# A change to a kernel

A Trainium2 kernel in Tile. Each change is traced through the code before it is run; then its result is given, and at the end why.

## The inputs

From the reference program:

~~~python
D_MODEL = 1024
BATCH = 1
SEQ = 256
DEPTH = 2
GRID_W = 64
CTX_LEN = 256
HEAD_DIM = 64
MIX_HEADS = D_MODEL // HEAD_DIM
A_Q_HEADS = MIX_HEADS // 2
A_KV_HEADS = A_Q_HEADS // 4
B_Q_HEADS = MIX_HEADS - A_Q_HEADS
B_KV_HEADS = B_Q_HEADS // 4
WINDOW = 128
BLOCK = 128
NA_ROWS = 8
NA_COLS = 16
NA_QCOLS = 16
NA_KCOLS = NA_QCOLS + NA_COLS
C_HEADS = D_MODEL // (2 * HEAD_DIM)
C_V_DIM = 2 * HEAD_DIM
D_FF = 4 * D_MODEL
ROPE_THETA = 10000.0
EPS = 1e-6
A_QW = A_Q_HEADS * HEAD_DIM
A_KVW = A_KV_HEADS * HEAD_DIM
B_QW = B_Q_HEADS * HEAD_DIM
B_KVW = B_KV_HEADS * HEAD_DIM
EVEN_WIDTHS = (A_QW, A_KVW, A_KVW, B_QW, B_KVW, B_KVW)
EVEN_IN = A_QW + 2 * A_KVW + B_QW + 2 * B_KVW
EVEN_OUT = A_QW + B_QW
C_QKW = C_HEADS * 2 * HEAD_DIM
C_VW = C_HEADS * C_V_DIM
ODD_IN = 2 * C_QKW + C_VW
A_HEADS = 6
A_NOPE = 64
A_ROPE = 32
A_V = 64
Q_LORA = 768
KV_LORA = 256
B_HEADS = 6
DILATED_PATTERNS = ((128, 1), (512, 4), (2048, 16))
C_HEADS_2 = 4
IDX_HEADS = 8
IDX_DIM = 64
def setup_inputs(seed=0):
    out = dict(first_inputs(seed))
    for name, value in second_inputs(seed + 1).items():
        if name != "x":
            out[name + "_2"] = value
    return out
def setup_inputs(seed=0):
    import zlib
    import numpy as np
    out = dict(_drawn_inputs(seed))
    spreads = {}
    factors = {'norm1_g': 5.11,
     'a_sink': 8.0,
     'b_rpb': 8.0,
     'lam_q1': 8.0,
     'lam_k1': 3.142,
     'lam_q2': 3.138,
     'subln_g': 6.192,
     'b_ada_2': 5.642,
     'q_norm_g_2': 8.0,
     'kv_norm_g_2': 8.0}
    for name, (base, spread) in spreads.items():
        noise = np.random.default_rng([zlib.crc32(name.encode()), seed]).standard_normal(out[name].shape)
        drawn = base * np.exp(spread * noise) if base else spread * noise
        out[name] = jnp.asarray(drawn.astype(out[name].dtype))
    for name, factor in factors.items():
        out[name] = (out[name] * factor).astype(out[name].dtype)
    return out
~~~

## The kernel

This version passes the check below. Parts that the changes do not touch are left out, as marked.

~~~python
import contextlib
import math
import numpy as np
import concourse.bass as bass
import concourse.tile as tile
from concourse import mybir
F32 = mybir.dt.float32
F32R = mybir.dt.float32r
I32 = mybir.dt.int32
AF = mybir.ActivationFunctionType
OP = mybir.AluOpType
AX = mybir.AxisListType
PSUM = bass.MemoryType.PSUM
# ... lines 14 to 19 left out
PACK = {}
# ... lines 21 to 63 left out
    for q0, c0, n in ((0, 0, 128), (128, 128, 256)):
# ... lines 65 to 77 left out
    def add(key, w, r0, nk, c0, nc_):
        plan.append((key, [(w[r0:r0 + 128 * nk, c0:c0 + nc_], 0, nc_)], nk, nc_))
    def group(key, w, c0, n=256):
# ... lines 81 to 96 left out
        for c0 in (0, 256):
            add("l0in", w, r0, 4, c0, 256)
    for c0 in (512, 768, 1024, 1280):
# ... lines 100 to 137 left out
        for hh in range(2):
# ... lines 139 to 149 left out
class Weights:
# ... lines 151 to 153 left out
        self.raws, self.ahead, self.bufs = raws, ahead, bufs
# ... lines 155 to 189 left out
    def get(self, key):
        i = self.i
        assert self.plan[i][0].startswith(key), (self.plan[i][0], key)
        end = len(self.plan)
        while self.i_split < min(end, i + 1 + self.ahead):
            while self.i_dma < min(end, self.i_split + self.raws):
                self._dma()
            self._split()
        self.i += 1
        return self.parts.pop(i)
def cols(c, n=128):
    return slice(n * c, n * c + n)
class Weave:
    def __init__(self):
        self.t, self.streams = 0.0, []
        self.done, self.free = {}, {}
    def spent(self, dur, key=None):
        self.t += dur
        if key is not None:
            self.done[key] = self.t
    def after(self, *keys):
        if any(k not in self.done for k, _ in keys):
            return None
        return max([0.0] + [self.done[k] + d for k, d in keys])
    def add(self, gen, first=False):
        s = [gen, next(gen, None)]
        if s[1] is not None:
            self.streams.insert(0, s) if first else self.streams.append(s)
# ... lines 218 to 235 left out
class Net:
    def __init__(self, nc, tc, A, out, pools):
        self.nc, self.tc, self.A, self.out = nc, tc, A, out
        self.sb, self.ps = pools
# ... lines 240 to 242 left out
    def k4(self, shape, dt=F32, name="k4"):
        return self.sb.tile(shape, dt, name=name, tag="K4", bufs=24)
# ... lines 245 to 251 left out
    def const(self, shape, dt=F32, name="c"):
        return self.sb.tile(shape, dt, name=name, tag=name, bufs=1)
# ... lines 254 to 262 left out
    def e(self, shape=(128, 512), dt=F32):
        return self.sb.tile(list(shape), dt, name="e", tag="e", bufs=6)
    def sm(self, shape, dt=F32):
        return self.sb.tile(list(shape), dt, name="sm", tag="sm", bufs=48)
    def psum(self, tag, shape=(128, 512)):
        bufs = {"mm": 4, "s": 2, "pt": 1, "om": 1}[tag]
        return self.ps.tile(list(shape), F32, name=tag, tag=tag, bufs=bufs)
    def mm3(self, ps, w, x, start, stop, skip=False):
        mm = self.nc.tensor.matmul
        mm(ps, w[0], x[0], start=start, stop=False, skip_group_check=skip)
        mm(ps, w[0], x[1], start=False, stop=False, skip_group_check=skip)
        mm(ps, w[1], x[0], start=False, stop=stop, skip_group_check=skip)
    def rsqrt(self, ss, n, scale, eps, pool=False):
# ... lines 276 to 281 left out
        V = self.nc.vector
# ... lines 283 to 287 left out
        for _ in range(3):
# ... lines 289 to 303 left out
    def after(self, dst, dep):
        self.nc.gpsimd.tensor_copy(dst[0:1, 0:1], dep[0:1, 0:1])
    def split(self, hi, lo, t, sh=None, lo_eng=None):
        nc = self.nc
        hf = hi.bitcast(F32)
        if sh is None:
            nc.scalar.copy(hi, t)
            return (lo_eng or nc.vector).tensor_tensor(lo, t, hf, op=OP.subtract)
        self.hi_op = nc.scalar.activation(hi, t, AF.Identity, bias=sh)
        return nc.vector.scalar_tensor_tensor(lo, t, sh, hf, op0=OP.add, op1=OP.subtract)
    def setup(self):
        nc, A = self.nc, self.A
        V = nc.vector
        self.ident = self.small(128)
# ... lines 318 to 333 left out
        def turn(t, name):
            p = self.psum("om")
            nc.tensor.transpose(p[:, :128], t, self.ident)
            t = self.small(128)
            V.tensor_copy(t, p[:, :128])
            return t
        v0 = rows(("c", "c_ctx", "c_2"))
        self.xin = []
        for nm in ("x", "ctx"):
# ... lines 343 to 352 left out
        th = self.sm([128, 24])
        nc.scalar.activation(th, vc[:, :24], AF.Tanh, scale=0.5)
        V.scalar_tensor_tensor(th, th, 1.0, vc[:, :24], op0=OP.add, op1=OP.mult)
        self.sc = self.small(24)
        V.tensor_scalar(self.sc, th, 0.5, None, op0=OP.mult)
# ... lines 358 to 375 left out
    def consts1(self, i, dep):
        names = (("perm", "cos", "sin"), ("maska", "maskb"), ("causal", "cos2", "sin2"))[i]
        c0, n = PACK[names[0]][0], sum(PACK[x][1] for x in names)
# ... lines 379 to 387 left out
        nc, A, V = self.nc, self.A, self.nc.vector
# ... lines 389 to 394 left out
    def lam(self):
        nc, A, V = self.nc, self.A, self.nc.vector
        lv = self.e([1, 256])
        for i, nm in enumerate(("lam_q1", "lam_k1", "lam_q2", "lam_k2")):
            nc.scalar.dma_start(lv[:, 64 * i:64 * i + 64], A[nm])
        s = self.sm([1, 2])
        pr = self.e([1, 64])
# ... lines 402 to 416 left out
    def ada_pe(self, w, g, dst, bias, bufs=4, ps="mm", dep=None):
# ... lines 418 to 431 left out
        pt = self.psum("om", [128, 2, 128])
# ... lines 433 to 435 left out
        for i, (dst, v, bias) in enumerate(items):
# ... lines 437 to 439 left out
        nc, V = self.nc, self.nc.vector
# ... lines 441 to 463 left out
    def start(self, first):
        nc, V, A = self.nc, self.nc.vector, self.A
# ... lines 466 to 468 left out
        def load(what):
            for o in what.split():
# ... lines 471 to 475 left out
                for part in range(2):
                    c0 = 1024 * part + 256 * q
# ... lines 478 to 484 left out
        ss = self.sm([128, 4])
# ... lines 486 to 493 left out
        def turn(r, k):
            pt = self.psum("s", [128, 2, 128])
            for t in range(2):
                nc.tensor.transpose(pt[:, t], self.xin[2 * r + t][:, cols(k)], self.ident)
            (nc.scalar.copy if k % 2 and r else V.tensor_copy)((self.hx, self.hc)[r][k], pt.rearrange("p a b -> p (a b)"))
# ... lines 499 to 644 left out
    def norm(self, l, which, r, h, a, ss=None):
        if ss is None:
            ss = self.sq_stats(h)
# ... lines 648 to 666 left out
    def wide_parts(self, key, a, k0, k1):
        mm = self.nc.tensor.matmul
# ... lines 669 to 714 left out
        nc, V = self.nc, self.nc.vector
# ... lines 716 to 739 left out
    def even_kv(self, wv, ab, pss):
        nc, V = self.nc, self.nc.vector
        kk = [self.k4([128, 2, 512], F32R, name="kp") for _ in range(2)]
        v = self.sb.tile([128, 4, 128], F32, name="v", tag="v", bufs=2)
        self.kk[ab], self.v[ab] = kk, v
        ts = []
        for ps in pss:
            t = self.e()
            nc.scalar.copy(t, ps)
            ts.append(t)
        t0 = wv.t
        def keys():
            t = ts[0]
            if ab == 0:
                yield lambda: max(t0 + 2, wv.free.get("om", 0))
                self.rope(t[:, 0:256])
                wv.spent(0.43)
                wv.free["om"] = wv.t + 1.4
            for kvh in range(2):
                own, oth = cols(kvh, 64), cols(1 - kvh, 64)
                d = kk[kvh]
                nc.scalar.copy(d[own, 0], t[own])
                V.tensor_tensor(d[own, 1], t[own], d[own, 0].bitcast(F32), op=OP.subtract)
                nc.scalar.copy(d[oth, 0], t[own])
                V.tensor_copy(d[oth, 1], d[own, 1].bitcast(F32))
            wv.done["k", ab] = wv.t
            yield lambda: max(t0 + 2 + 0.5, wv.free.get("pt", 0))
            pt = self.psum("pt", [128, 4, 128])
            for tt in range(4):
                nc.tensor.transpose(pt[:, tt], ts[1][:, cols(tt)], self.ident)
            V.tensor_copy(v, pt)
            wv.spent(0.43, ("v", ab))
            wv.free["pt"] = wv.t + 1.6
        wv.add(keys(), True)
    def even_wide(self, wv, a, use):
        pss = [self.psum("mm") for _ in range(2)]
        for kh in range(2):
            wh, wl = self.W.get("l0in")
            for k in range(4):
# ... lines 779 to 782 left out
                wv.spent(1.28)
                yield lambda: 0
        use(pss)
    def even_products(self, wv, a, dep):
# ... lines 787 to 791 left out
        def vectors(g):
# ... lines 793 to 795 left out
            wv.spent(4.0)
# ... lines 797 to 801 left out
        for op in "q0 q1 a2 kv a3 o0 a4 o1 a5 o2 o3".split():
# ... lines 803 to 810 left out
    def even_out(self, wv, g):
        wh, wl = self.W.get("l0out")
        ys = self.ys
        yield lambda: wv.after((("y", 3, 1), 1.5))
        for m in range(2):
            ps = self.psum("mm")
            for k in range(4):
                self.mm3(ps, (wh[:, k, cols(m)], wl[:, k, cols(m)]), (ys[k][:, 0], ys[k][:, 1]), k == 0, k == 3)
                wv.spent(0.64)
                yield lambda: 0
            for r, h in enumerate((self.hx, self.hc)):
# ... lines 822 to 833 left out
    def even_scores(self, ab, j, ctx, qt, us, q, kk):
        nc, V = self.nc, self.nc.vector
        kvh = j // 2
        nm = self.sm([128, 2])
        sm = self.sm([128, 2])
        es = []
        sink = self.nsink[:, 2 * j:2 * j + 2]
        if ctx:
# ... lines 842 to 846 left out
            V.tensor_reduce(nm, s2, axis=AX.X, op=OP.max, negate=True)
            if ab == 0:
                V.tensor_tensor(nm, nm, sink, op=OP.min)
        for hh in range(2):
            c = slice(hh, hh + 1)
            if ctx:
                e = self.e([128, 256])
                nc.scalar.activation(e, s2[:, hh], AF.Exp, bias=nm[:, c], accum_out=sm[:, c])
                es.append(e)
# ... lines 856 to 860 left out
            if qt == 0:
                b, ev, sv = (us[hh][:, 128:640] if ab else self.K["maska"][:, 256:768]), e, s
            else:
                b = us[hh] if ab else self.masks
# ... lines 865 to 867 left out
            V.tensor_tensor_reduce(ev, sv, b, -1.0, sink[:, c] if ab == 0 else 3.0e38,
                                   op0=OP.add, op1=OP.min, accum_out=nm[:, c])
            nc.scalar.activation(e, e, AF.Exp, bias=nm[:, c], scale=-1.0, accum_out=sm[:, c])
            es.append(e)
        if ab == 0:
            d = self.sm([128, 2])
            V.tensor_tensor(d, nm, sink, op=OP.subtract)
            nc.scalar.activation(d, d, AF.Exp)
            V.tensor_tensor(sm, sm, d, op=OP.add)
        rs = self.sm([128, 2])
        V.reciprocal(rs, sm)
        return es, rs
    def even_heads(self, wv):
        units = [(ab, j, ctx, qt) for ab in range(2) for j in range(4) for ctx in (False, True) for qt in range(2)]
        us = None
        for n, (ab, j, ctx, qt) in enumerate(units):
            need = [(("q", ab, j), 4), (("k", ab), 4)]
            if n:
                need.append((("s", n - 1), 2.6))
            if n > 1:
                need.append((("b", n - 2), 0.0))
            yield lambda: wv.after(*need)
            if not ctx and qt == 0:
                self.ys[4 * ab + j] = self.k4([128, 2, 512], F32R, name="y")
                us = None if ab == 0 else [self.fill_u(2 * j + hh) for hh in range(2)]
            q = {j: self.q[ab, j]}
            es, rs = self.even_scores(ab, j, ctx, qt, us, q, self.kk[ab])
            wv.spent(0.43 if ctx else 0.86, ("s", n))
            wv.add(self.even_values(wv, n, ab, j, ctx, qt, es, rs), True)
    def even_values(self, wv, n, ab, j, ctx, qt, es, rs):
        nc, V = self.nc, self.nc.vector
        nkt = 2 if ctx else 4
        yield lambda: wv.after((("s", n), 4 - 1.5 * ctx), (("v", ab), 1.0), *([(("b", n - 1), 0.0)] if n else []))
        PT = self.sb.tile([128, nkt, 2, 128], F32, name="PT", tag="PT", bufs=2)
        for hh, e in enumerate(es):
            yield lambda: wv.free.get("pt", 0)
            V.tensor_scalar(e, e, rs[:, hh:hh + 1], None, op0=OP.mult)
            pt = self.psum("pt", [128, nkt, 128])
            for kt in range(nkt):
                nc.tensor.transpose(pt[:, kt], e[:, cols(kt)], self.ident)
            if hh:
                nc.scalar.copy(PT[:, :, hh], pt)
            else:
                V.tensor_copy(PT[:, :, hh], pt)
            wv.spent(0.107 * nkt)
            wv.free["pt"] = wv.t + 1.6
        wv.done["b", n] = wv.t
        yield lambda: None if n and ("o", n - 1) not in wv.done else max(
            wv.done["b", n] + 1.6, wv.free.get("om", 0) if qt == 0 else 0)
        if qt == 0:
            self.o = self.psum("om", [128, 256])
        o = self.o
        for i in range(nkt):
            for hh in range(2):
                nc.tensor.matmul(o[64 * hh:64 * hh + 64, cols(qt)], self.v[ab][:, 4 - nkt + i, cols(j // 2, 64)],
                                 PT[:, i, hh], start=i == 0, stop=i == nkt - 1)
        wv.spent(0.22 * nkt / 2, ("o", n))
        wv.free["om"] = math.inf
        if qt:
            c = cols(int(ctx), 256)
            y = self.ys[4 * ab + j]
            self.split(y[:, 0, c], y[:, 1, c], o)
            wv.done["y", 4 * ab + j, int(ctx)] = wv.t
            wv.free["om"] = wv.t + 1.4
    def block1_l0(self):
        nc, V = self.nc, self.nc.vector
# ... lines 934 to 936 left out
        self.ub = [self.k4([128, 768], name="ub") for _ in range(2)]
        for u in self.ub:
            self.after(u, dep)
            nc.gpsimd.memset(u, 0.0)
        self.q, self.kk, self.v, self.ys = {}, {}, {}, {}
        wv = Weave()
# ... lines 943 to 947 left out
        ws = [self.W.get("l0out") for _ in range(4)]
        a = (self.feats(8, 512, F32R, "ahi"), self.feats(8, 512, F32R, "alo"))
        for r, h in enumerate((self.hx, self.hc)):
# ... lines 951 to 954 left out
        def done(r):
# ... lines 956 to 958 left out
        self.mlp0(a, done)
        return a1
    def mlp0(self, a, done):
        nc, V = self.nc, self.nc.vector
        hs = [self.hx, self.hc]
        hid = {}
        def relu2(e, m, ps):
            hh, hl = hid[e]
            r = self.e()
            nc.scalar.activation(r, ps, AF.Relu)
            t = self.e()
            V.scalar_tensor_tensor(t, ps, 0.0, r, op0=OP.max, op1=OP.mult)
            self.split(hh[m // 2][:, m % 2], hl[m // 2][:, m % 2], t, lo_eng=nc.gpsimd)
        jobs = self.ada_jobs()
        ends, turns = [], []
        for e in range(9):
            if e < 8:
                hid[e] = [[self.k4([128, 2, 512], F32R, name="hid") for _ in range(2)] for _ in range(2)]
                if e == 0:
                    self.wide("m0w1", a, lambda g, m, ps: relu2(e, 2 * g + m, ps), groups=2, order="x")
                else:
                    for g in range(2):
                        self.wide("m0w1", a, lambda _, m, ps: relu2(e, 2 * g + m, ps))
# ... lines 982 to 986 left out
            x = [[t[:, i] for t in part for i in range(2)] for part in hid.pop(e - 1)]
            if e == 8:
                ws = [self.W.get("m0w2") for _ in range(4)]
                for r, h in enumerate(hs):
# ... lines 991 to 994 left out
                    done(r)
            else:
                for g in range(4):
                    wh, wl = self.W.get("m0w2")
                    for m in range(2):
                        ps = self.psum("mm")
                        for k in range(4):
                            self.mm3(ps, (wh[:, k, cols(m)], wl[:, k, cols(m)]), (x[0][k], x[1][k]), k == 0, k == 3)
                        for r, h in enumerate(hs):
# ... lines 1004 to 1007 left out
    def mlp1(self, a):
        nc, V = self.nc, self.nc.vector
        hx = self.hx
        hid = {}
        def relu2(e, g, ps):
            hh, hl = hid[e]
            r = self.e()
            nc.scalar.activation(r, ps, AF.Relu)
# ... lines 1016 to 1018 left out
            self.split(hh[:, 2 * g:2 * g + 2], hl[:, 2 * g:2 * g + 2], tv, lo_eng=nc.gpsimd)
        acc = [[self.psum("mm") for _ in range(2)] for _ in range(2)]
# ... lines 1021 to 1027 left out
        for e in range(8):
            hid[e] = [self.k4([128, 4, 256], F32R, name="hid") for _ in range(2)]
            for g in range(2):
                relu2(e, g, self.narrow("m1w1", a, "s").rearrange("p a b -> p (a b)"))
            if e == 0:
                xt = [self.k4([128, 1024], name="xt") for _ in range(2)]
                for k in range(0, 8, 4):
                    for t in range(2):
                        pt = self.psum("om" if t else "pt", [128, 4, 128])
                        for kk in range(4):
                            nc.tensor.transpose(pt[:, kk], hx[k + kk][:, cols(t)], self.ident)
                        nc.scalar.copy(xt[t][:, 128 * k:128 * k + 512], pt)
# ... lines 1040 to 1043 left out
            for i in range(4):
                w = self.W.get("m1w2")
                for t in range(2):
                    product(e - 1, i, t, w)
            del hid[e - 1]
        ws = [self.W.get("m1w2") for _ in range(4)]
        hi4, lo4 = ([self.k4([128, 4, 256], F32R, name=n) for _ in range(2)] for n in ("ahi", "alo"))
        rstds = []
        for t in range(2):
            for i in (0, 2, 1, 3):
                product(7, i, t, ws[i])
            ss = self.sm([128, 2])
            x = xt[t]
            z = self.k4([128, 1024], name="z")
            for i in range(2):
# ... lines 1059 to 1062 left out
                nc.scalar.activation(junk, x[:, c], AF.Square, accum_out=ss[:, i:i + 1])
            s1 = self.sm([128, 1])
            V.tensor_tensor(s1, ss[:, 0:1], ss[:, 1:2], op=OP.add)
# ... lines 1066 to 1080 left out
    def turn_input(self, u, i, t, hi4, lo4):
        nc = self.nc
        pt = self.psum("s" if i else "pt", [128, 4, 128])
        for k in range(4):
            nc.tensor.transpose(pt[:, k], u[:, cols(k)], self.ident)
        hv, lv = (f[i][:, :, cols(t)] for f in (hi4, lo4))
        nc.scalar.copy(hv, pt)
# ... lines 1088 to 1090 left out
    def odd_q(self, wv, g, a):
        nc, V = self.nc, self.nc.vector
        qd = [self.k4([128, 2, 2, 256], F32R, name="qd") for _ in range(2)]
        self.qs[g] = qd
        ps = self.psum("mm", [128, 2, 256])
        for kh in range(2):
            wh, wl = self.W.get("l1q")
            for k in range(4):
# ... lines 1099 to 1102 left out
                wv.spent(0.64)
# ... lines 1104 to 1107 left out
        def rest():
            for hh in range(2):
                yield lambda: max(t0 + (8 if g < 2 else 2.2), wv.free.get("om", 0))
                self.rope(t[:, hh])
                wv.spent(0.43)
                wv.free["om"] = wv.t + 0.9
            for m in range(2):
                own, oth = cols(m, 64), cols(1 - m, 64)
                d = qd[m]
                nc.scalar.copy(d[own, :, 0], t[own])
                V.tensor_tensor(d[own, :, 1], t[own], d[own, :, 0].bitcast(F32), op=OP.subtract)
                nc.scalar.copy(d[oth, :, 0], t[own])
                V.tensor_tensor(d[oth, :, 1], t[own], d[own, :, 0].bitcast(F32), op=OP.subtract)
            wv.done["q", g] = wv.t
        wv.add(rest(), True)
    def odd_k(self, wv, g, a):
        nc, V = self.nc, self.nc.vector
        ks = [self.k4([128, 2, 512], F32R, name="ks") for _ in range(2)]
        self.ks[g] = ks
        pss = [self.psum("mm") for _ in range(2)]
        for kh in range(2):
            wh, wl = self.W.get("l1k")
            for k in range(4):
# ... lines 1131 to 1134 left out
                wv.spent(1.28)
                yield lambda: 0
        ts = []
        for ps in pss:
            t = self.e()
            nc.scalar.copy(t, ps)
            ts.append(t)
        t0 = wv.t
        def rest():
            for hh, t in enumerate(ts):
                yield lambda: max(t0 + 2.2 + 0.5 * hh, wv.free.get("om", 0))
                self.rope(t[:, 0:256])
                wv.spent(0.43)
                wv.free["om"] = wv.t + 0.9
                for m in range(2):
                    own, oth = cols(m, 64), cols(1 - m, 64)
                    d = ks[hh][:, m]
                    nc.scalar.copy(d[own], t[own])
                    V.tensor_tensor(d[oth], t[own], d[own].bitcast(F32), op=OP.subtract)
                wv.done["k", g, hh] = wv.t
        wv.add(rest(), True)
    def odd_v(self, wv, g, a):
        nc = self.nc
        pss = [self.psum("mm", [128, 2, 256]) for _ in range(2)]
        for kh in range(2):
            wh, wl = self.W.get("l1v")
            for k in range(4):
# ... lines 1162 to 1166 left out
                wv.spent(1.28)
# ... lines 1168 to 1170 left out
        nc.scalar.copy(v[:, 2:4], pss[1])
        self.vs[g] = v
        wv.done["v", g] = wv.t
    def odd_scores(self, g, hh, qt):
        nc, V = self.nc, self.nc.vector
        qd, ks = self.qs[g], self.ks[g]
        nm = self.sm([128, 2])
        sm = self.sm([128, 2])
        es = []
        for m in range(2):
            s = self.psum("mm" if g == 3 and qt and 1 else "s")
            for i in range(2):
                nc.tensor.matmul(s, qd[m][:, hh, i, cols(qt)], ks[hh][:, m], start=i == 0, stop=i == 1)
            V.tensor_reduce(nm[:, m:m + 1], s, axis=AX.X, op=OP.max, negate=True)
            e = self.e()
            nc.scalar.activation(e, s, AF.Exp, bias=nm[:, m:m + 1], accum_out=sm[:, m:m + 1])
            es.append(e)
        r = self.sm([128, 2])
        V.reciprocal(r, sm)
        cf = self.sm([128, 1])
        V.scalar_tensor_tensor(cf, sm[:, 0:1], self.nlam, r[:, 1:2], op0=OP.mult, op1=OP.mult)
        V.scalar_tensor_tensor(es[0], es[1], cf, es[0], op0=OP.mult, op1=OP.add)
        return es[0], r
    def odd_heads(self, wv):
        units = [(g, hh, qt) for g in range(4) for hh in range(2) for qt in range(2)]
        for n, (g, hh, qt) in enumerate(units):
            need = [(("q", g), 3), (("k", g, hh), 3)]
            if n:
                need.append((("s", n - 1), 2.6))
            if n > 1:
                need.append((("b", n - 2), 0.0))
            yield lambda: wv.after(*need)
            e, r = self.odd_scores(g, hh, qt)
            wv.spent(0.86, ("s", n))
            wv.add(self.odd_values(wv, n, g, hh, qt, e, r), True)
    def odd_values(self, wv, n, g, hh, qt, e, r):
        nc = self.nc
        need = [(("s", n), 6), (("v", g), 1.2)]
        if n:
            need.append((("b", n - 1), 1.6))
        yield lambda: wv.after(*need)
        if hh + qt == 0:
            self.on = self.k4([128, 2, 2, 128], name="on")
            self.ss = self.sm([128, 4])
        on, ss = self.on, self.ss
        pt = self.psum("pt", [128, 4, 128])
        for kt in range(4):
            nc.tensor.transpose(pt[:, kt], e[:, cols(kt)], self.ident)
        PT = self.sb.tile([128, 4, 128], F32, name="PT1", tag="PT", bufs=2)
        (nc.scalar.copy if qt else nc.vector.tensor_copy)(PT, pt)
        wv.spent(0.43, ("b", n))
        yield lambda: None if n and ("o", n - 1) not in wv.done else max(wv.done["b", n] + 1.6, wv.free.get("om", 0))
        o = self.psum("om", [128, 128])
        for kt in range(4):
            nc.tensor.matmul(o, PT[:, kt], self.vs[g][:, kt, cols(hh)], start=kt == 0, stop=kt == 3)
        d = on[:, hh, qt]
        nc.scalar.activation(d, o, AF.Copy, scale=r[:, 0:1])
        junk = self.e([128, 128])
        nc.scalar.activation(junk, d, AF.Square, accum_out=ss[:, 2 * hh + qt:2 * hh + qt + 1])
        wv.spent(0.86, ("o", n))
        wv.free["om"] = wv.t + 0.9
        if hh + qt == 2:
            wv.add(self.odd_norm(wv, g, on, ss), True)
    def odd_norm(self, wv, g, on, ss):
        nc, V = self.nc, self.nc.vector
        rstd = self.rsqrt(ss, 4, 1.0 / 128, 1e-6)
        y = self.k4([128, 2, 2, 256], F32R, name="yo")
        self.ys[g] = y
        for hh in range(2):
# ... lines 1240 to 1243 left out
        for hh in range(2):
            yield lambda: t0 + 6 + 0.4 * hh
            pt = self.psum("pt", [128, 2, 128])
            for qt in range(2):
                nc.tensor.transpose(pt[:, qt], on[:, hh, qt], self.ident)
            pf = pt.rearrange("p a b -> p (a b)")
            nc.scalar.activation(y[:, 0, hh], pf, AF.Copy, scale=self.subg)
            V.scalar_tensor_tensor(y[:, 1, hh], pf, self.subg, y[:, 0, hh].bitcast(F32), op0=OP.mult, op1=OP.subtract)
            wv.spent(0.21)
        wv.done["y", g] = wv.t
    def odd_out(self, wv):
        for kh in range(2):
            ws = [self.W.get("l1out") for _ in range(4)]
            pss = {}
            for p0, p1 in (((0, 2), (2, 4)) if kh else ((0, 4),)):
                yield lambda: wv.after((("y", 2 * kh + (p1 - 1) // 2), 1.3))
                x = [[self.ys[2 * kh + k // 2][:, p, k % 2] if 2 * kh + k // 2 in self.ys else None for k in range(4)]
                     for p in range(2)]
                for g, (wh, wl) in enumerate(ws):
                    if p0 == 0:
                        pss[g] = self.psum("mm", [128, 2, 256])
                    for k in range(p0, p1):
                        for m in range(2):
                            self.mm3(pss[g][:, m], (wh[:, k, cols(m)], wl[:, k, cols(m)]), (x[0][k], x[1][k]),
                                     k == 0 and m == 0, k == 3, skip=True)
                        wv.spent(0.64)
                        yield lambda: 0
                    if p1 == 4:
                        for m in range(2):
                            self.resid(1, 16, 2 * g + m, 0, self.hx, pss[g][:, m])
    def odd_products(self, wv, a):
        yield lambda: 0
        for kind, g in (("q", 0), ("q", 1), ("k", 0), ("v", 0), ("k", 1), ("v", 1),
                        ("q", 2), ("k", 2), ("v", 2), ("q", 3), ("k", 3), ("v", 3)):
            yield from {"q": self.odd_q, "k": self.odd_k, "v": self.odd_v}[kind](wv, g, a)
        yield from self.odd_out(wv)
    def block1_l1(self, a):
        self.qs, self.ks, self.vs, self.ys = {}, {}, {}, {}
        wv = Weave()
        wv.add(self.odd_heads(wv))
        wv.add(self.odd_products(wv, a))
        wv.run()
        a = (self.feats(8, 256, F32R, "ahi"), self.feats(8, 256, F32R, "alo"))
        self.norm(1, 2, 0, self.hx, a)
        return a
    SEGS = ((0, 128, 0), (128, 256, 1))
    def e2(self, n):
        return self.sb.tile([128, n], F32, name="e2", tag="e2", bufs=8)
# ... lines 1292 to 1313 stand in the diff
        t = wv.t
        for i in range(8):
            t += 3.0
            yield lambda: t
            for c0, n, qt in self.SEGS:
                c = slice(c0, c0 + n)
                m8 = self.sm([128, 8])
                V.max(m8, sc[:, c])
                V.match_replace(sc[:, c], m8, sc[:, c], MARK)
        V.tensor_scalar(sel, sc, MARK, NEG, op0=OP.is_gt, op1=OP.mult)
# ... lines 1324 to 1379 stand in the diff
        vabc = [self.k4([128, 1024], name="vabc") for _ in range(2)]
        gain = self.k4([128, 1024], name="lgain")
        self.after(gain, a[0][0].bitcast(F32))
        nc.sync.dma_start(gain[:, 0:768], A["q_norm_g_2"][l].partition_broadcast(128))
        nc.sync.dma_start(gain[:, 768:1024], A["kv_norm_g_2"][l].partition_broadcast(128))
        lat = [self.k4([128, 1024], name="lat") for _ in range(2)]
        cst = [self.sm([128, 4]) for _ in range(2)]
        wi = self.sm([128, 2, 8])
        pss = {}
        def token_step(i, t, w):
            key, k0, nk, n = steps[i]
            if k0 == 0:
                pss[t, key] = self.psum("mm" if key < 2 else "s", [128, n])
            ps = pss[t, key]
            for k in range(nk):
                kk = k0 + k
                self.mm3(ps, (a[0][kk][:, cols(t)], a[1][kk][:, cols(t)]), (w[0][:, k], w[1][:, k]), kk == 0, kk == 7)
            if k0 + nk < 8:
                return
            if key == 2:
                nc.scalar.copy(vabc[t][:, 384:768], ps[:, 0:384])
                V.tensor_scalar(wi[:, t], ps[:, 384:392], 8.0 ** -0.5, None, op0=OP.mult)
            elif key == 3:
                nc.scalar.copy(vabc[t][:, 768:1024], ps)
            else:
# ... lines 1405 to 1407 left out
                for j in range(key + 1):
                    cc = slice(256 * j, 256 * j + 512 // (key + 1))
                    nc.scalar.activation(junk[:, cc], ps[:, cc], AF.Square, accum_out=cst[t][:, key + j:key + j + 1])
# ... lines 1411 to 1421 left out
        for i in range(len(steps) + LAG):
            if i < len(steps):
                ws[i] = self.W.get(("b2c", "b2c", "b2vb", "b2vc")[steps[i][0]])
                token_step(i, 0, ws[i])
            if i >= LAG:
                token_step(i - LAG, 1, ws.pop(i - LAG))
# ... lines 1428 to 1430 left out
        chi4, clo4 = ([self.k4([128, 4, 256], F32R, name=n) for _ in range(2)] for n in ("chi", "clo"))
        chi, clo = ([t[:, i] for t in f for i in range(4)] for f in (chi4, clo4))
        for t in range(2):
            for i in range(2):
                pt = self.psum("om" if i else "pt", [128, 4, 128])
                for k in range(4):
                    nc.tensor.transpose(pt[:, k], lat[t][:, 512 * i + 128 * k:512 * i + 128 * k + 128], self.ident)
                hv, lv = (f[i][:, :, cols(t)] for f in (chi4, clo4))
                nc.scalar.copy(hv, pt)
# ... lines 1440 to 1443 left out
        lng, lnb = (self.row(A[nm][l], last_lo) for nm in ("ln_g_2", "ln_b_2"))
# ... lines 1445 to 1452 left out
        yt = self.feats(8, 256, name="yt")
        sg = self.feats(8, 256, name="sg")
        yh, yl = self.feats(8, 256, F32R, "yh"), self.feats(8, 256, F32R, "yl")
        qb, kb = (self.k4([128, 3, 256], name="qkb") for _ in range(2))
        mk = self.k4([128, 2, 256], name="misc")
        ki, kr = mk[:, 1], mk[64:96, 0]
        qi = self.k4([128, 4, 256], name="qi")
        sel = self.sb.tile([128, 384], F32, name="sel", tag="sel", bufs=1)
        qa = [self.k4([96, 3, 256], name="qa") for _ in range(2)]
        ka = [self.k4([96, 3, 256], name="ka") for _ in range(2)]
        qkc = self.k4([128, 4, 256], name="qkc")
        wv = Weave()
        def one(key):
            wh, wl = self.W.get(key)
            ps = self.psum("mm", [128, 256])
            for k in range(8):
                self.mm3(ps, (wh[:, k], wl[:, k]), (a[0][k], a[1][k]), k == 0, k == 7)
                if k % 2:
                    wv.spent(0.71)
                    yield lambda: 0
            return ps
        def two(key):
            ps = self.psum("mm", [128, 2, 256])
            for kh in range(2):
                wh, wl = self.W.get(key)
                for k in range(4):
                    kk = 4 * kh + k
                    for m in range(2):
                        self.mm3(ps[:, m], (wh[:, k, cols(m)], wl[:, k, cols(m)]), (a[0][kk], a[1][kk]),
                                 kk == 0 and m == 0, kk == 7, skip=True)
                    wv.spent(0.71)
                    yield lambda: 0
            return ps
        def dilated(i):
            ps = yield from one("b2qb")
            nc.scalar.mul(qb[:, i], ps, 0.125)
            ps = yield from one("b2kb")
            nc.scalar.copy(kb[:, i], ps)
            wv.done["dil", i] = wv.t
        def gate(g):
            ps = yield from two("b2g")
            for m in range(2):
                k = 2 * g + m
                th = self.e2(256)
                nc.scalar.activation(th, ps[:, m], AF.Tanh, scale=0.5)
                V.scalar_tensor_tensor(sg[k], th, 1.0, ps[:, m], op0=OP.add, op1=OP.mult)
                wv.add(gated(k), True)
        def gated(k):
# ... lines 1501 to 1507 stand in the diff
            ps = yield from one("b2misc")
            nc.scalar.copy(ki[0:64], ps[0:64])
            V.tensor_copy(ki[64:128], ps[0:64])
            nc.scalar.copy(kr, ps[64:96])
            self.rope2(kr, ps, 1.0)
            yield from dilated(1)
            for g in range(2):
                ps = yield from two("b2qi")
                nc.scalar.copy(qi[:, 2 * g:2 * g + 2], ps)
                wv.done["qi", g] = wv.t
            yield from dilated(2)
            wh, wl = self.W.get("b2uk")
            for i in range(3):
                ps = self.psum("mm", [128, 256])
                for k in range(2):
                    self.mm3(ps, (wh[:, k, cols(i)], wl[:, k, cols(i)]), (chi[6 + k], clo[6 + k]), k == 0, k == 1)
                for hh in range(2):
                    h = 2 * i + hh
                    (V.tensor_copy if hh else nc.scalar.copy)(ka[h // 3][0:64, h % 3], ps[cols(hh, 64)])
                wv.spent(0.71)
                yield lambda: 0
            wh, wl = self.W.get("b2uv")
            for t in range(2):
                ps = self.psum("mm", [128, 384])
                for k in range(2):
                    self.mm3(ps, (chi[6 + k][:, cols(t)], clo[6 + k][:, cols(t)]), (wh[:, k], wl[:, k]), k == 0, k == 1)
                nc.scalar.copy(vabc[t][:, 0:384], ps)
                wv.spent(1.05)
                yield lambda: 0
            for hh in range(2):
                w2 = [self.W.get("b2uq") for _ in range(3)]
                V.tensor_copy(ka[hh][64:96], kr.unsqueeze(1).to_broadcast([32, 3, 256]))
                for i in range(3):
                    ps = self.psum("mm", [128, 256])
                    for k in range(6):
                        wh, wl = w2[k // 2]
                        self.mm3(ps, (wh[:, k % 2, cols(i)], wl[:, k % 2, cols(i)]), (chi[k], clo[k]), k == 0, k == 5)
                        if k % 2:
                            wv.spent(0.71)
# ... lines 1547 to 1549 left out
                    wv.done["lat", 3 * hh + i] = wv.t
# ... lines 1551 to 1553 left out
            nc.scalar.copy(qkc[:, 2:4], ps)
            wv.done["qkc"] = wv.t
            for g in (2, 1, 0, 3):
                yield from gate(g)
        def table(h, add=None):
            b = self.sb.tile([128, 384], F32, name="bb", tag="bb", bufs=3)
            if h < 3 and l == 0:
                self.after(b, qb[:, 0])
# ... lines 1562 to 1565 left out
        units = []
        for h in range(6):
            p = cols(h % 2, 64)
            units.append(([("dil", h // 2)], lambda t, h=h, p=p: qb[p, h // 2, t], lambda t, h=h, p=p: kb[p, h // 2, t],
                          lambda kt, h=h: vabc[kt][:, 384 + 64 * h:448 + 64 * h], lambda h=h: table(h), yt[3 + h // 2]))
        for h in range(6):
            units.append(([("lat", h)], lambda t, h=h: qa[h // 3][:, h % 3, t], lambda t, h=h: ka[h // 3][:, h % 3, t],
                          lambda kt, h=h: vabc[kt][:, 64 * h:64 * h + 64],
                          lambda: (lambda qt: tri[:, 128:256] if qt == 0 else tri), yt[h // 2]))
        for h in range(4):
            p = cols(h % 2, 64)
            units.append((["qkc", "sel"], lambda t, h=h, p=p: qkc[p, h // 2, t], lambda t, h=h, p=p: qkc[p, 2 + h // 2, t],
                          lambda kt, h=h: vabc[kt][:, 768 + 64 * h:832 + 64 * h], lambda h=h: table(6 + h, sel),
                          yt[6 + h // 2]))
        wv.add(self.block2_heads(wv, units))
        wv.add(self.indexer(wv, qi, ki, wi, sel))
        wv.add(products())
        wv.run()
        z = [self.k4([128, 1024], name="z") for _ in range(2)]
        if l == 0:
            hi4, lo4 = ([self.k4([128, 4, 256], F32R, name=n) for _ in range(2)] for n in ("ahi", "alo"))
            hi, lo = ([t[:, i] for t in f for i in range(4)] for f in (hi4, lo4))
        mvs = []
        st = self.sb.tile([128, 2, 2, 6], F32, name="st", tag="st", bufs=1)
        def out_tok(g, t, ws):
            ps = self.psum("mm")
            for i, (wh, wl) in enumerate(ws):
                for k in range(2):
                    kk = 2 * i + k
                    self.mm3(ps, (yh[kk][:, cols(t)], yl[kk][:, cols(t)]), (wh[:, k], wl[:, k]), kk == 0, kk == 7)
# ... lines 1596 to 1615 left out
        for g in range(2):
            ws = [self.W.get("b2o") for _ in range(4)]
# ... lines 1618 to 1623 left out
        def resid(t, dep):
# ... lines 1625 to 1631 left out
            nc.scalar.activation(z[t], z[t], AF.Identity, bias=nb, scale=r2)
# ... lines 1633 to 1636 left out
    def rope2(self, x, ps, scale):
        nc = self.nc
        t = self.e([128, 256])[64:96]
        nc.vector.scalar_tensor_tensor(t, ps[96:128], scale, self.K["sin2"][96:128], op0=OP.mult, op1=OP.mult)
# ... lines 1641 to 1646 left out
def build(nc, tc, A, out, stop=9):
    with tc.tile_pool(name="sb", bufs=1) as sb, tc.tile_pool(name="ps", bufs=1, space=PSUM) as ps:
        net = Net(nc, tc, A, out, (sb, ps))
# ... lines 1650 to 1675 left out
~~~

## The check

Each version is built for the chip and then run in the instruction-level simulator with its race detector on. The run must end, and the outputs must be finite and agree with the reference within bounds. A version can fail by a data race, a semaphore race, a deadlock, NaN or inf, wrong values, a read of memory that it has not written, or a refusal by the build. The simulator fills memory that was never written with NaN and refuses most reads of bytes that still belong to an earlier tile. Tile gives a tile its slot at its first write; tiles of one tag take their slots in the order in which the code first writes them, while other ready work may be reordered; a deadlock over slots is found when the kernel is built. The race detector takes semaphore waits and drains, with what follows from them, as order. Queue order serves between TensorE's matmuls and transposes, except in the row-tile case below; on another engine it does not order a compute instruction's write after an earlier compute instruction's read, whatever the distance. It also counts as data races, when nothing orders them, two engines on one PSUM bank and 32-partition quadrant, reads included; two matmuls from different row tiles of one tiling mode into one bank and quadrant; and two Pool instructions in which different Q7 cores both read or both write the same 16 partitions, the cores being counted from each operand's start partition. A wait on an engine's compute instruction covers its earlier compute instructions. Most reads of SBUF or PSUM bytes last written under another tensor's name are refused, padding included.

## Change 1, to the kernel above

~~~diff
--- before.py
+++ after.py
@@ -1292,22 +1292,25 @@
     def indexer(self, wv, qi, ki, w, sel):
         nc, V = self.nc, self.nc.vector
         sc = self.sb.tile([128, 384], F32, name="score", tag="score", bufs=1)
-        for h in range(8):
-            need = [(("qi", h // 4), 2.5)] + ([(("ix", h - 1), 1.8)] if h else [])
+        for hp in range(4):
+            need = [(("qi", hp // 2), 2.0)] + ([(("ix", hp - 1), 2.2)] if hp else [])
             yield lambda: wv.after(*need)
-            pr = cols(h % 2, 64)
-            s = self.psum("s", [128, 384])
+            ss = [self.psum("mm", [128, 384]) for _ in range(2)]
             for c0, n, qt in self.SEGS:
-                nc.tensor.matmul(s[:, c0:c0 + n], qi[pr, h // 2, cols(qt)], ki[pr, 0:n], start=True, stop=True)
-            r = self.e2(384)
-            nc.scalar.activation(r, s, AF.Relu, scale=0.125)
-            for c0, n, qt in self.SEGS:
-                if h == 0:
-                    V.tensor_scalar(sc[:, c0:c0 + n], r[:, c0:c0 + n], w[:, qt, h:h + 1], None, op0=OP.mult)
-                else:
-                    V.scalar_tensor_tensor(sc[:, c0:c0 + n], r[:, c0:c0 + n], w[:, qt, h:h + 1], sc[:, c0:c0 + n],
-                                           op0=OP.mult, op1=OP.add)
-            wv.spent(0.65, ("ix", h))
+                for hh in range(2):
+                    pr = cols(hh, 64)
+                    nc.tensor.matmul(ss[hh][:, c0:c0 + n], qi[pr, hp, cols(qt)], ki[pr, 0:n], start=True, stop=True)
+            for hh in range(2):
+                h = 2 * hp + hh
+                r = self.e2(384)
+                nc.scalar.activation(r, ss[hh], AF.Relu, scale=0.125)
+                for c0, n, qt in self.SEGS:
+                    if h == 0:
+                        V.tensor_scalar(sc[:, c0:c0 + n], r[:, c0:c0 + n], w[:, qt, h:h + 1], None, op0=OP.mult)
+                    else:
+                        V.scalar_tensor_tensor(sc[:, c0:c0 + n], r[:, c0:c0 + n], w[:, qt, h:h + 1], sc[:, c0:c0 + n],
+                                               op0=OP.mult, op1=OP.add)
+            wv.spent(0.5, ("ix", hp))
         tri = self.K["causal"][:, 128:256]
         for c0 in (0, 256):
             V.scalar_tensor_tensor(sc[:, c0:c0 + 128], tri, FILL / NEG, sc[:, c0:c0 + 128], op0=OP.mult, op1=OP.add)
@@ -1324,56 +1327,63 @@
         wv.done["sel"] = wv.t
     def block2_heads(self, wv, units):
         nc, V = self.nc, self.nc.vector
-        biases = {}
-        for n, (need, qf, kf, vf, bias, yt) in enumerate(units):
-            need = [(x, 3.0) for x in need] + ([(("s", n - 1), 2.0)] if n else []) + ([(("b", n - 2), 0.0)] if n > 1 else [])
+        np_ = len(units) // 2
+        bias, es, PTs = {}, {}, {}
+        def start(p):
+            if p < np_ and p not in bias and all(x in wv.done for x in units[2 * p][0]):
+                bias[p] = [u[4]() for u in units[2 * p:2 * p + 2]]
+        def scores(p):
+            us = units[2 * p:2 * p + 2]
+            start(p)
+            nm, sm = self.sm([128, 2, 2]), self.sm([128, 2, 2])
+            ss = [self.psum("s", [128, 384]) for _ in range(2)]
+            e = [self.e2(384) for _ in range(2)]
+            for c0, w, qt in self.SEGS:
+                for hh, u in enumerate(us):
+                    nc.tensor.matmul(ss[hh][:, c0:c0 + w], u[1](cols(qt)), u[2](slice(0, w)), start=True, stop=True)
+            for hh in range(2):
+                b = bias[p][hh]
+                for c0, w, qt in self.SEGS:
+                    V.tensor_tensor_reduce(e[hh][:, c0:c0 + w], ss[hh][:, c0:c0 + w], b(qt), -1.0, 3.0e38, op0=OP.add,
+                                           op1=OP.min, accum_out=nm[:, hh, qt:qt + 1])
+                    nc.scalar.activation(e[hh][:, c0:c0 + w], e[hh][:, c0:c0 + w], AF.Exp, bias=nm[:, hh, qt:qt + 1],
+                                         scale=-1.0, accum_out=sm[:, hh, qt:qt + 1])
+            for hh in range(2):
+                rs = self.sm([128, 2])
+                V.reciprocal(rs, sm[:, hh])
+                for c0, w, qt in self.SEGS:
+                    V.tensor_scalar(e[hh][:, c0:c0 + w], e[hh][:, c0:c0 + w], rs[:, qt:qt + 1], None, op0=OP.mult)
+            es[p] = e
+            del bias[p]
+            start(p + 1)
+        def turn(p):
+            PT = PTs[p] = self.sb.tile([128, 3, 2, 128], F32, name="PT2", tag="PT", bufs=2)
+            for hh, e in enumerate(es.pop(p)):
+                pt = self.psum("mm" if hh else "pt", [128, 3, 128])
+                for i in range(3):
+                    nc.tensor.transpose(pt[:, i], e[:, cols(i)], self.ident)
+                (nc.scalar.copy if hh else V.tensor_copy)(PT[:, :, hh], pt)
+        def values(p):
+            PT = PTs.pop(p)
+            o = self.psum("om", [128, 256])
+            for qt in range(2):
+                for kt in range(qt + 1):
+                    for hh in range(2):
+                        nc.tensor.matmul(o[64 * hh:64 * hh + 64, cols(qt)], units[2 * p + hh][3](kt), PT[:, qt + kt, hh],
+                                         start=kt == 0, stop=kt == qt)
+            nc.scalar.copy(units[2 * p][5], o)
+            wv.done["y", p] = wv.t
+        for p in range(np_ + 2):
+            need = [(x, 2.0) for x in units[2 * p][0]] if p < np_ else []
+            need += [(("s", p - 1), 6.0 if p <= np_ else 2.0)] if p else []
             yield lambda: wv.after(*need)
-            for m in (n, n + 1):
-                if m < len(units) and m not in biases and all(x in wv.done for x in units[m][0]):
-                    biases[m] = units[m][4]()
-            b = biases.pop(n)
-            nm = self.sm([128, 2])
-            sm = self.sm([128, 2])
-            s = self.psum("s", [128, 384])
-            e = self.e2(384)
-            for c0, w, qt in self.SEGS:
-                nc.tensor.matmul(s[:, c0:c0 + w], qf(cols(qt)), kf(slice(0, w)), start=True, stop=True)
-                V.tensor_tensor_reduce(e[:, c0:c0 + w], s[:, c0:c0 + w], b(qt), -1.0, 3.0e38, op0=OP.add, op1=OP.min,
-                                       accum_out=nm[:, qt:qt + 1])
-                nc.scalar.activation(e[:, c0:c0 + w], e[:, c0:c0 + w], AF.Exp, bias=nm[:, qt:qt + 1], scale=-1.0,
-                                     accum_out=sm[:, qt:qt + 1])
-            wv.spent(0.65, ("s", n))
-            wv.add(self.block2_values(wv, n, e, sm, vf, units[n - n % 2][3], yt), True)
-    def block2_values(self, wv, n, e, sm, vf, vf0, yt):
-        nc, V = self.nc, self.nc.vector
-        hh = n % 2
-        yield lambda: wv.after((("s", n), 4.0), *([(("b", n - 1), 0.0)] if n else []))
-        yield lambda: wv.free.get("pt", 0)
-        if hh == 0:
-            self.PT2 = self.sb.tile([128, 3, 2, 128], F32, name="PT2", tag="PT", bufs=2)
-        PT = self.PT2
-        rs = self.sm([128, 2])
-        V.reciprocal(rs, sm)
-        for c0, w, qt in self.SEGS:
-            V.tensor_scalar(e[:, c0:c0 + w], e[:, c0:c0 + w], rs[:, qt:qt + 1], None, op0=OP.mult)
-        pt = self.psum("pt", [128, 3, 128])
-        for i in range(3):
-            nc.tensor.transpose(pt[:, i], e[:, cols(i)], self.ident)
-        (nc.scalar.copy if hh else V.tensor_copy)(PT[:, :, hh], pt)
-        wv.spent(0.33, ("b", n))
-        wv.free["pt"] = wv.t + 1.3
-        if hh == 0:
-            return
-        yield lambda: max(wv.done["b", n] + 1.4, wv.free.get("om", 0))
-        o = self.psum("om", [128, 256])
-        for qt in range(2):
-            for kt in range(qt + 1):
-                for h2, v in enumerate((vf0, vf)):
-                    nc.tensor.matmul(o[64 * h2:64 * h2 + 64, cols(qt)], v(kt), PT[:, qt + kt, h2],
-                                     start=kt == 0, stop=kt == qt)
-        nc.scalar.copy(yt, o)
-        wv.spent(0.9, ("y", n // 2))
-        wv.free["om"] = wv.t + 1.2
+            if 0 < p <= np_:
+                turn(p - 1)
+            if p < np_:
+                scores(p)
+            if p > 1:
+                values(p - 2)
+            wv.spent(2.4 if 1 < p < np_ else 1.2, ("s", p))
     def block2_layer(self, l, a, resid):
         nc, V, A = self.nc, self.nc.vector, self.A
         tri = self.K["causal"]
@@ -1501,7 +1511,7 @@
             yield lambda: wv.after((("y", k + 3 if k < 3 else k - 3 if k < 6 else k), 0.0))
             th = self.e2(256)
             V.scalar_tensor_tensor(th, sg[k], 0.5, yt[k], op0=OP.mult, op1=OP.mult)
-            self.split(yh[k], yl[k], th, lo_eng=nc.gpsimd)
+            self.split(yh[k], yl[k], th, lo_eng=V if k > 5 else nc.gpsimd)
         def products():
             yield lambda: 0
             yield from dilated(0)
~~~

### Trace

1. Hunks in diff order.
 - `indexer`: eight single-head steps on tag "s" become four pair steps on two "mm" tiles `[128, 384]`. The keys ("ix", hp), the delays 2.0 and 2.2, and the spent time 0.5 change.
 - `block2_heads`/`block2_values`: sixteen units become eight pairs in a software pipeline `turn(p-1)`, `scores(p)`, `values(p-2)`. It touches "s" (2 bufs), "pt" (1), "mm" (4), "om" (1), "bb" (3), "PT" (2), "e2" (8) and "sm".
 - The wait list becomes `units[2 * p][0]` with delay 2.0, plus ("s", p-1) with delay 6.0.
 - `gated`: the low part for k > 5 moves from Pool to VectorE.

2. Indexer banks. `ss[0]` is fed by rows 0:64 and `ss[1]` by rows 64:128, each in its own "mm" tile, so no bank takes two row tiles. Within one bank both segments use the same row tile, and they write disjoint columns with start and stop set. ScalarE reads all 384 columns (128 + 256), all written. For hp=0, h=0 initialises `sc` and h=1 adds; hp=3 uses qi[:, 3] and w index 7. qi[:, 2:4] is published as ("qi", 1), and `hp // 2` is 1 for hp 2 and 3. This closes.

3. Are four "mm" slots enough? `one` or `two` holds one tile across yields. The indexer holds two, with both readers issued before it yields. `turn` holds one, copied at once. The most in code order is three, so no cycle forms. `scores` takes two "s" tiles, read in the same step; `values` takes one "om" tile, copied in the same step.

4. PT and e lifetimes. At p=2: `turn(1)` writes PT[1], `scores(2)` runs, and `values(0)` reads PT[0]. At p=3, `turn(2)` needs a third PT, and PT[0]'s readers were issued at p=2. Two slots suffice. e2 holds two tiles of pair p-1 until `turn`, then two new ones, plus short-lived indexer and gate tiles, whose readers follow in the same step. `gated`'s th is likewise local. "bb": after `scores(p)` has read its two tables, `start(p + 1)` makes two more. The fourth waits on a table whose readers are already issued. This closes.

5. Values. `o[0:64]` and `o[64:128]` lie in different quadrants. qt=0 is one start+stop matmul per head; qt=1 starts and then accumulates at kt=1. The start for qt=1 clears only bits of finished qt=0 columns, as the Trainium skill's PSUM page describes (bits, not data, over bank and quadrants). PT index qt+kt is 0, 1, 2. Lhs and PT both span 128 rows, so there is one row tile. The final trips p=8 (turn 7, values 6) and p=9 (values 7) have no units in `need`, and keys ("s", 7) and ("s", 8) exist. This closes.

6. Gated. k > 5 means yt[6], yt[7], from pairs 6 and 7. `y` key p: pairs 0-2 are yt[3..5], pairs 3-5 are yt[0..2], so the mapping in `gated` still fits. VectorE on SBUF operands is legal, and both th and yh start at partition 0.

7. Readiness of the second head. Previously each unit waited for its own key. Now the wait uses `units[2 * p][0]` only. For dilated pairs both heads carry ("dil", h // 2), and the last pairs carry "qkc" and "sel" alike. For latent pairs the heads carry ("lat", 2j) and ("lat", 2j+1). Pair 3 waits for ("lat", 0) but reads `qa[0][:, 1, t]`, published by ("lat", 1). `start` checks the same first key. Question: does the weave place `scores(3)` before the write of qa[0][:, 1]?

8. The clock by hand, assuming the first ready stream in list order runs (heads, indexer, products). `products` yields 0, so it is always ready and time moves by `spent`. `one` costs 4 x 0.71, `two` 8 x 0.71.
 - dil 0 done at 5.68. Heads may run at 7.68; at 7.81 p=0 runs, s0 = 9.01.
 - misc ends at 9.72; dil 1 at 15.40. Pair 1 is due at 17.40 and runs at 17.53, s1 = 18.73.
 - qi 0 at 22.28. Indexer hp=0 runs at 24.41 (to 24.91); hp=1, due 27.11, at 27.75 (to 28.25). qi 1 at 28.96.
 - hp=2, due 30.96, at 31.09 (to 31.59); hp=3, due 33.79, at 34.43 (to 34.93). dil 2 at 35.64. The top-k steps spend nothing.
 - Pair 2 is due at 37.64. `uk` steps reach 36.35, 37.06, 37.77; p=2 runs there with 2.4, s2 = 40.17.
 - `uv` reaches 41.22 and 42.27. Latent head 0 takes 42.98, 43.69, 44.40, so ("lat", 0) = 44.40.
 - Pair 3 is due at max(44.40 + 2.0, 40.17 + 6.0) = 46.40.
 - Latent head 1 takes 45.11, 45.82, 46.53.

9. At 46.53 the sixth matmul group of head 1 has been issued, its `wv.spent(0.71)` counted, and its evacuation into qa has not. Lines 1547 to 1549 are left out. `one` has `wv.spent(0.71)` then `yield lambda: 0` inside the same `if k % 2`. If this loop does likewise, control returns to the weave at 46.53, past 46.40. Heads stands ahead of products and runs. ("lat", 1) is not in `wv.done`, and nothing in the new wait demands it. The old form asked for ("lat", 1) itself, so this exposure comes with the change.

10. Consequence. `scores(3)` issues the matmul with `units[7][1](cols(qt))` = `qa[0][:, 1, cols(qt)]` in code order before the copy and rotation that fill it. Tile orders a read after writes issued earlier only; the later write merely becomes a write after this read. The qa[0] tile has its slot already from head 0's write, so the middle 256 columns hold bytes never written under this name. `ka[0][:, 1]` is complete: its low rows come from `uk`, and its 64:96 from the `V.tensor_copy` at hh=0.

11. Other latent pairs. s3 becomes 46.53 + 2.4 = 48.93, so pair 4 is due at 54.93. ("lat", 2) comes at 51.06 and ("lat", 3) at 53.19, before that. Pair 5 waits for ("s", 4) + 6.0 and ("lat", 4) + 2.0. Pair 4 runs at about 55.3 and ends near 57.7, so pair 5 is due near 63.7, after the latent products. Only pair 3 is exposed.

12. Weighing. Banks, slots, accumulation and the pipeline ends close. One fault remains: the pair wait covers only the first latent head, and the counted schedule puts `scores(3)` 0.13 ahead of that head's evacuation. It rests on the unseen yield and the weave's selection rule, both suggested by the printed siblings. The forecast is a read of qa bytes that this tile has not yet had written.

Verdict before the run: it reads memory that it has not written, or goes out of bounds (chance of passing: 24 in 100).

### Result

The version read memory that it had not written, or went out of bounds.

~~~text
RuntimeError: Attempt to read data for sbuf tensor qa_10577 (id: 1612) accessed memory that's potentially conflicting with
  - tmp_10560 (line 244, 
~~~

## Trying a fix

Steps 7 to 10 found it: qa_10577 (id 1612) is the tile `scores(3)` reads at `qa[0][:, 1]` before ("lat", 1); tmp_10560, from line 244 in `k4`, held those K4 bytes earlier. The message is cut there. Both units' keys must gate the pair and `start`.

~~~diff
--- before.py
+++ after.py
@@ -1331,5 +1331,5 @@
         bias, es, PTs = {}, {}, {}
         def start(p):
-            if p < np_ and p not in bias and all(x in wv.done for x in units[2 * p][0]):
+            if p < np_ and p not in bias and all(x in wv.done for u in units[2 * p:2 * p + 2] for x in u[0]):
                 bias[p] = [u[4]() for u in units[2 * p:2 * p + 2]]
         def scores(p):
@@ -1375,5 +1375,5 @@
             wv.done["y", p] = wv.t
         for p in range(np_ + 2):
-            need = [(x, 2.0) for x in units[2 * p][0]] if p < np_ else []
+            need = [(x, 2.0) for u in units[2 * p:2 * p + 2] for x in u[0]]
             need += [(("s", p - 1), 6.0 if p <= np_ else 2.0)] if p else []
             yield lambda: wv.after(*need)
~~~

Pair 3 now waits for ("lat", 1), so its read is issued after the write of `qa[0][:, 1]`. For p = 8 and 9 the slice is empty. Every added key is published by `products`, which waits for no head, so the weave cannot stall. Tile counts per step stay the same. The remaining risk is a second fault in the regrouped banks or slots that this read hid. Chance of passing: 82 in 100.

The patched version passed the check.

The run confirms that gating on both units' keys cures the fault; nothing ran on a chip. The first try's "is the tile `scores(3)` reads" rests on left-out lines, 1547 to 1549 and the weave's choice of stream in 218 to 235: no run names the head. In the forecast, "Every added key is published by `products`" is too wide: the repeated "sel" comes from `indexer`. The `start` hunk, untested alone, reorders no `qa` access.

## Why change 1 failed

The check's description decides the case: most reads of bytes that still belong to an earlier tile are refused. Tile derives dependencies from accesses in traced order, so a later write cannot serve an earlier read. Before the change each unit put its own key into `need`, so no head's scores were traced before its queries. A chip would give wrong values: the matmul would take bytes left by an earlier tile as queries (not run).

The trace in hindsight. The cause was reached properly. Steps 7 to 10 decided it, and the recount of step 8 agrees, as do 48.93, 54.93, 51.06 and 53.19 in step 11. Step 12 is false in "0.13 ahead of that head's evacuation": 0.13 is how far 46.53 lies past the due time 46.40. On the trace's own clock the scores run at 46.53 and spend 2.4, so the evacuation follows at 48.93. Step 9 guessed the unseen yield and step 8 assumed the stream choice of the weave. The failing result settles that some `qa` read came too early, but not which head; the pass of the patched version bears out the missing key.

To carry over. When a change merges units into one scheduled step, check that the merged wait covers what every unit needs, by its own key or by one that is published only later, especially where most pairs share a key and only some have two.
